# A change to a kernel

A Trainium2 kernel in Tile for eight cores. Each change is traced through the code before it is run; then its result is given, and at the end why.

## The reference

~~~python
import jax, jax.numpy as jnp
from jax import lax
import numpy as np
D_MODEL = 1024
BATCH = 1
SEQ = 1024
DEPTH = 1
DEC_BATCH = 1
DEC_SEQ = 256
PAST_LEN = 128
D_MIX = D_MODEL
D_CONV = D_MIX // 2
D_FOURIER = D_MIX - D_CONV
CONV_HEADS = 8
FOURIER_GROUPS = 8
FOURIER_GROUP_DIM = D_FOURIER // FOURIER_GROUPS
CONV_WIDTH = 3
CONV_PAD = (CONV_WIDTH - 1) // 2
D_IN = 3 * D_CONV + D_FOURIER
N_EXPERTS = 16
CAPACITY_FACTOR = 2
D_FF = 2816
EPS = 1e-6
kernel_name = "hybrid_conv_fourier_ec_encoder"
def rmsnorm(x, g):
    xf = x.astype(jnp.float32)
    var = jnp.mean(xf * xf, axis=-1, keepdims=True)
    return (xf * lax.rsqrt(var + EPS) * g.astype(jnp.float32)).astype(x.dtype)
def short_conv_mixer(u_b, u_c, u_x, conv_w):
    v = u_c * u_x
    s = v.shape[1]
    vp = jnp.pad(v, ((0, 0), (CONV_PAD, CONV_PAD), (0, 0)))
    y = conv_w[0] * vp[:, 0:s]
    for k in range(1, CONV_WIDTH):
        y = y + conv_w[k] * vp[:, k:k + s]
    return u_b * y
def fourier_mixer(u):
    bn, s, _ = u.shape
    ug = u.reshape(bn, s, FOURIER_GROUPS, FOURIER_GROUP_DIM).astype(jnp.float32)
    f = jnp.fft.fft2(ug, axes=(1, 3), norm="ortho")
    return jnp.real(f).reshape(bn, s, D_FOURIER).astype(u.dtype)
def expert_choice_moe(h, w_router, w_gate, w_up, w_down):
    bn, s, d = h.shape
    t = bn * s
    xt = h.reshape(t, d)
    logits = jnp.einsum("td,de->te", xt.astype(jnp.float32), w_router.astype(jnp.float32))
    aff = jax.nn.softmax(logits, axis=-1)
    cap = CAPACITY_FACTOR * t // N_EXPERTS
    gates, idx = lax.top_k(aff.T, cap)
    xe = jnp.take(xt, idx, axis=0)
    a = jnp.einsum("ecd,edf->ecf", xe, w_gate)
    b = jnp.einsum("ecd,edf->ecf", xe, w_up)
    ye = jnp.einsum("ecf,efd->ecd", jax.nn.silu(a) * b, w_down)
    ye = ye * gates[..., None].astype(ye.dtype)
    out = jnp.zeros_like(xt).at[idx.reshape(-1)].add(ye.reshape(-1, d))
    return out.reshape(bn, s, d)
def encoder_trunk(x, norm_mix, w_in, conv_w, g_conv, g_fourier, w_out,
                  norm_ffn, w_router, w_gate, w_up, w_down, norm_final):
    for l in range(DEPTH):
        h = rmsnorm(x, norm_mix[l])
        u = jnp.einsum("bsd,de->bse", h, w_in[l])
        u_b, u_c, u_x, u_f = jnp.split(u, [D_CONV, 2 * D_CONV, 3 * D_CONV], axis=-1)
        y_conv = rmsnorm(short_conv_mixer(u_b, u_c, u_x, conv_w[l]), g_conv[l])
        y_four = rmsnorm(fourier_mixer(u_f), g_fourier[l])
        y_mix = jnp.concatenate([y_conv, y_four], axis=-1)
        x = x + jnp.einsum("bse,ed->bsd", y_mix, w_out[l])
        x = x + expert_choice_moe(rmsnorm(x, norm_ffn[l]), w_router[l],
                                  w_gate[l], w_up[l], w_down[l])
    return rmsnorm(x, norm_final)
def setup_float32(seed: int = 0) -> dict:
    key = jax.random.key(0)
    ks = jax.random.split(key, 16)
    f32 = jnp.float32
    nrm = lambda k, shape, scale: jax.random.normal(k, shape, f32) * scale
    gain = lambda k, shape: 1.0 + 0.02 * jax.random.normal(k, shape, f32)
    return {
        "x_prompt": jax.random.normal(ks[0], (BATCH, SEQ, D_MODEL), f32),
        "x_sample": jax.random.normal(ks[1], (DEC_BATCH, DEC_SEQ, D_MODEL), f32),
        "norm_mix": gain(ks[2], (DEPTH, D_MODEL)),
        "w_in": nrm(ks[3], (DEPTH, D_MODEL, D_IN), D_MODEL ** -0.5),
        "conv_w": nrm(ks[4], (DEPTH, CONV_WIDTH, D_CONV), CONV_WIDTH ** -0.5),
        "g_conv": gain(ks[5], (DEPTH, D_CONV)),
        "g_fourier": gain(ks[6], (DEPTH, D_FOURIER)),
        "w_out": nrm(ks[7], (DEPTH, D_MIX, D_MODEL), D_MIX ** -0.5),
        "norm_ffn": gain(ks[8], (DEPTH, D_MODEL)),
        "w_router": nrm(ks[9], (DEPTH, D_MODEL, N_EXPERTS), D_MODEL ** -0.5),
        "w_gate": nrm(ks[10], (DEPTH, N_EXPERTS, D_MODEL, D_FF), D_MODEL ** -0.5),
        "w_up": nrm(ks[11], (DEPTH, N_EXPERTS, D_MODEL, D_FF), D_MODEL ** -0.5),
        "w_down": nrm(ks[12], (DEPTH, N_EXPERTS, D_FF, D_MODEL), D_FF ** -0.5),
        "norm_final": gain(ks[13], (D_MODEL,)),
    }
def reference_float32(x_prompt, x_sample, norm_mix, w_in, conv_w, g_conv, g_fourier, w_out,
              norm_ffn, w_router, w_gate, w_up, w_down, norm_final):
    y_prompt = encoder_trunk(x_prompt, norm_mix, w_in, conv_w, g_conv, g_fourier, w_out,
                             norm_ffn, w_router, w_gate, w_up, w_down, norm_final)
    y_sample = encoder_trunk(x_sample, norm_mix, w_in, conv_w, g_conv, g_fourier, w_out,
                             norm_ffn, w_router, w_gate, w_up, w_down, norm_final)
    return (y_prompt, y_sample)
_drawn_inputs = setup_float32
def setup_float32(seed=0):
    import zlib
    import numpy as np
    out = dict(_drawn_inputs(seed))
    spreads = {}
    factors = {'g_conv': 4.461, 'g_fourier': 4.509, 'norm_ffn': 5.091, 'norm_final': 2.739}
    for name, (base, spread) in spreads.items():
        noise = np.random.default_rng([zlib.crc32(name.encode()), seed]).standard_normal(out[name].shape)
        drawn = base * np.exp(spread * noise) if base else spread * noise
        out[name] = __import__('jax').numpy.asarray(drawn.astype(out[name].dtype))
    for name, factor in factors.items():
        out[name] = (out[name] * factor).astype(out[name].dtype)
    return out
def setup_inputs():
    return {k: jnp.asarray(v).astype(jnp.bfloat16) for k, v in setup_float32(0).items()}
def reference(**inputs):
    out = reference_float32(**{k: v.astype(jnp.float32) for k, v in inputs.items()})
    return jax.tree.map(lambda v: v.astype(jnp.bfloat16), out)
~~~

## The kernel

This version passes the check below. Parts that the changes do not touch are left out, as marked.

~~~python
import math
from contextlib import ExitStack
import ml_dtypes
import numpy as np
import concourse.bass as bass
from concourse import mybir
from concourse.libnrt import PhysicalAddress, get_dma_mask_from_physical, logical_to_physical_core_id
BF = mybir.dt.bfloat16
HF = mybir.dt.float16
F32 = mybir.dt.float32
ALU = mybir.AluOpType
ACTF = mybir.ActivationFunctionType
AX = mybir.AxisListType
EPS = 1e-6
MESH = ("core_a", "core_b", "hbm")
RING = 42
# ... lines 17 to 19 left out
def input_shard_spec():
    return {
        "w_gate": (None, MESH, None, None),
        "w_up": (None, MESH, None, None),
        "w_down": (None, MESH, None, None),
# ... lines 25 to 28 left out
def _bf(a):
    return np.ascontiguousarray(np.asarray(a, np.float64).astype(np.float32).astype(ml_dtypes.bfloat16))
def _hf(a):
    return np.ascontiguousarray(np.asarray(a, np.float64).astype(np.float16))
def _tables():
    c = np.arange(64)[:, None]
    d = np.arange(64)[None, :]
    t8 = np.zeros((64, 8, 2, 64))
    for r in range(8):
        ang = 2 * np.pi * (c * d / 64.0 + r / 8.0)
        t8[:, r, 0] = np.cos(ang) / 8.0
        t8[:, r, 1] = -np.sin(ang) / 8.0
    tr = np.zeros((128, 12, 128))
# ... lines 42 to 45 left out
    p = np.arange(128)[:, None]
    q = np.arange(128)[None, :]
    t2 = np.zeros((128, 8, 2, 128))
    for b in range(8):
        ph = 2 * np.pi * ((p * (b + 8 * q)) % 1024) / 1024.0
        t2[:, b, 0] = np.cos(ph)
        t2[:, b, 1] = np.sin(ph)
    ident = np.eye(128)
    iota = np.tile(np.arange(128)[None, :], (128, 1))
    iota_bd = -np.ones((128, 4, 32))
    for pp in range(128):
        iota_bd[pp, pp // 32] = np.arange(32)
    ssum = np.zeros((128, 128))
    for pp in range(128):
# ... lines 60 to 66 stand in the diff
    misc[:, 7] = np.arange(128) // 32 * 128
    misc[:, 8] = misc[:, 7] + 512
    misc[:, 9] = np.arange(128) // 32 * 32
    bones = np.zeros((128, 128))
    bones[:64, :64] = YS * YS / 512
    bones[64:, 64:] = 1.0 / 512
    cst = np.concatenate([ident, iota, iota_bd.reshape(128, 128), later, ssum, misc, bones], axis=1)
    return _hf(tr.reshape(128, 1536)), _hf(t2.reshape(128, 2048)), _bf(cst)
def kernel(tc, ins, outs):
    nc = tc.nc
    V, S, G, PE, SY = nc.vector, nc.scalar, nc.gpsimd, nc.tensor, nc.sync
    groups = [list(range(8))]
# ... lines 79 to 85 left out
    h2d = nc.dram_tensor("h2_rows", [1024, 1280], HF)
    es = ExitStack()
    with es:
        wp = es.enter_context(tc.sbuf_pool(name="wring", bufs=1))
        pp = es.enter_context(tc.sbuf_pool(name="pers", bufs=1))
        ps = es.enter_context(tc.psum_pool(name="ps", bufs=1))
        def bank(name):
            return ps.tile([128, 512], F32, name=name, tag="bank", bufs=5)
        def acc(name, i):
            return ps.tile([128, 512], F32, name=name, tag=f"acc{i}", bufs=1)
        chunks = [("w_in", q, c, kh) for q in (3, 1, 2, 0) for c in range(2) for kh in range(2)]
        for e in range(2):
            for fb in range(11):
                for wname in ("w_gate", "w_up"):
                    for kh in range(2):
                        chunks.append((wname, e, fb, kh))
            for hh in range(2):
                for jp in range(11):
                    chunks.append(("w_down", e, hh, jp))
        loaded = {}
        gate = {}
        loads = []
        state = {"next": 0}
        def load_next():
            i = state["next"]
            if i >= len(chunks):
                return
            state["next"] = i + 1
            w, e, a, b = chunks[i]
            pool, tag, bufs = wp, "w", RING
            if w == "w_down":
                t = pool.tile([128, 2, 512], BF, name=f"wt{i}", tag=tag, bufs=bufs)
                src = ins[w][0, e, b * 256 : (b + 1) * 256, a * 512 : (a + 1) * 512].rearrange("(j p) n -> p j n", p=128)
            elif w == "w_in":
                t = pool.tile([128, 4, 256], BF, name=f"wt{i}", tag=tag, bufs=bufs)
                src = w_in[0, b * 512 : (b + 1) * 512, e * 512 + a * 256 : e * 512 + (a + 1) * 256].rearrange("(k p) n -> p k n", p=128)
            else:
                t = pool.tile([128, 4, 256], BF, name=f"wt{i}", tag=tag, bufs=bufs)
                src = ins[w][0, e, b * 512 : (b + 1) * 512, a * 256 : (a + 1) * 256].rearrange("(k p) n -> p k n", p=128)
            throttled(SY.dma_start(out=t[:], in_=src))
            loaded[chunks[i]] = t
# ... lines 127 to 130 left out
            if gate and len(loads) <= gate["n"] + lim:
                after = gate["mm"]
            if after:
                tc.add_manual_dep(
                    d.ins,
                    after,
                    mybir.DependencyInfo(mybir.DependencyClass.Sync, mybir.DependencyReason.DATA),
                    reason="stream depth",
                )
        def open_stream(mm, lim):
# ... lines 141 to 147 stand in the diff
        gcols = pp.tile([128, 4, 8], F32, name="gcols")
        gfin = pp.tile([128, 1280], BF, name="gfin")
        wr = pp.tile([128, 8, 16], BF, name="wr")
        wr2 = pp.tile([128, 8, 2, 16], BF, name="wr2")
        x_own = pp.tile([128, 1280], BF, name="x_own")
        x1 = pp.tile([128, 1280], F32, name="x1")
        h2 = pp.tile([128, 1280], HF, name="h2")
# ... lines 155 to 162 stand in the diff
        w2send = pp.tile([128, 32], HF, name="w2send")
        w2all = pp.tile([128, 8, 32], HF, name="w2all")
        wo = pp.tile([128, 8, 1024], BF, name="wo", tag="big", bufs=1)
        ysx = pp.tile([128, 28, 128], BF, name="ysx", tag="mid", bufs=1)
        epst = pp.tile([128, 1], F32, name="epst")
        G.memset(epst[:], EPS)
        S.preload_act_table_set("natural_log_exp_and_others")
        def rsq(dst, src):
            S.activation(dst, src, ACTF.Ln, bias=epst[:])
            S.activation(dst, dst, ACTF.Exp, scale=-0.5)
        p1s = ExitStack()
        p1 = p1s.enter_context(tc.sbuf_pool(name="p1", bufs=1))
        uf = p1.tile([128, 8, 160], HF, name="uf")
        vr = p1.tile([64, 8, 160], HF, name="vr")
        br = p1.tile([64, 8, 160], HF, name="br")
        cc_es = ExitStack()
# ... lines 179 to 189 stand in the diff
        xsv = xs[0, :, :].rearrange("t (h j d) -> j t h d", h=2, j=4)
        def x_sample(eng, j):
            eng.dma_start(out=x_own[32 * j : 32 * j + 32, 1024:1280].rearrange("p (h d) -> p h d", h=2), in_=xsv[j])
        S.dma_start(out=cst[:].rearrange("p a b -> p (a b)"), in_=cst_d[:, :])
        for j, eng in enumerate((S, S, SY, G)):
            x_sample(eng, j)
        G.dma_start(out=growm[:], in_=ins["norm_mix"][0, :].rearrange("(k p) -> k p", p=128))
        for _ in range(12):
            load_next()
        trt = p1.tile([128, 12, 128], HF, name="trt")
        SY.dma_start(out=trt[:].rearrange("p a b -> p (a b)"), in_=tr_d[:, :])
        for _ in range(4):
            load_next()
        t2t = p1.tile([128, 8, 2, 128], HF, name="t2t")
        SY.dma_start(out=t2t[:].rearrange("p a b c -> p (a b c)"), in_=t2_d[:, :])
        cwr = p1.tile([3, 64], BF, name="cwr")
# ... lines 206 to 210 left out
        wos = p1.tile([128, 1024], BF, name="wos")
# ... lines 212 to 216 left out
        vp = p1.tile([64, 1026], HF, name="vp")
        vs = p1.tile([64, 258], HF, name="vs")
# ... lines 219 to 221 left out
        wz = pp.tile([128, 512], BF, name="wz")
# ... lines 223 to 225 left out
        ms_es = ExitStack()
        ms_es.enter_context(tc.manual_schedule(engines={mybir.EngineType.PE, mybir.EngineType.DVE, mybir.EngineType.Activation}))
        def warm(t, n):
            for _ in range(n):
# ... lines 230 to 232 left out
        xn = p1.tile([128, 1280], HF, name="xn")
        hT = p1.tile([128, 8, 160], HF, name="hT", tag="hT", bufs=1)
        ssumf = pp.tile([128, 128], F32, name="ssumf")
        warm(bank("wm"), 10)
        S.activation(junk[:, 0:1024], x_own[:, 0:1024], ACTF.Square, scale=1.0 / 32, accum_out=sst[:, 0:1])
        V.tensor_copy(identh[:], ident)
        V.tensor_copy(ssumf[:], ssum)
        rsq(rst[:, 0:1], sst[:, 0:1])
        V.tensor_scalar(xn[:, 0:1024], x_own[:, 0:1024], rst[:, 0:1], None, ALU.mult)
        ptx = [bank("ptx0"), bank("ptx1")]
        ptv = [t[:].bitcast(HF) for t in ptx]
        for h in range(2):
            for q in range(4):
                PE.transpose(ptv[h][:, q * 128 : (q + 1) * 128], xn[:, (4 * h + q) * 128 : (4 * h + q + 1) * 128], identh[:])
        V.scalar_tensor_tensor(h2[:, 1024:1280], x_own[:, 1024:1280], 1.0 / 1024, x_own[:, 1024:1280], ALU.mult, ALU.mult, accum_out=sst[:, 1:2])
        prb = bank("prb")
        PE.matmul(prb[:, 0:1], ssumf[:], sst[:, 1:2], start=True, stop=True)
        PE.transpose(prb[:].bitcast(BF)[:, 8:16], growm[:], ident[0:8, 0:8])
        rsq(rst[:, 1:2], prb[:, 0:1])
        V.tensor_copy(gcols[:, 0, :], prb[:].bitcast(BF)[:, 8:16])
        V.tensor_scalar(xn[:, 1024:1280], x_own[:, 1024:1280], rst[:, 1:2], None, ALU.mult)
        for h in range(2):
            PE.transpose(ptv[h][:, 512:640], xn[:, (8 + h) * 128 : (9 + h) * 128], identh[:])
        V.tensor_tensor(
            hT[:, 0:4, 0:128],
            ptv[0][:, 0:512].rearrange("p (k t) -> p k t", k=4),
            gmix[:, 0:4].unsqueeze(2).broadcast_to([128, 4, 128]),
# ... lines 260 to 278 left out
        def project(q):
            out = []
            for c in range(2):
                t = bank(f"pp{q}{c}")
                for kh in range(2):
                    for m in range(2):
                        for k in range(4):
                            mm = PE.matmul(
# ... lines 287 to 291 left out
                                skip_group_check=True,
# ... lines 293 to 295 left out
        def halves(t, c, dst):
            for hf in range(2):
                yield t[64 * hf : 64 * hf + 64, 0:320].rearrange("p (m t) -> p m t", m=2), dst[:, 4 * c + hf : 4 * c + 4 : 2, :], hf
        def send(dst, src, sem):
            return cc.remote_dma_broadcast_einops(dst, src, remote_sem=sem, rearrange="R p S c -> S p R c")
# ... lines 301 to 307 left out
        pf, _ = project(3)
# ... lines 309 to 321 left out
        pcq, _ = project(1)
        for c in range(2):
            S.activation(csb[:, c], pcq[c][:, 0:320], ACTF.Copy)
        pxq, _ = project(2)
# ... lines 326 to 329 left out
        cc.wait_inc(s_f, inc_f, acquire=[uf[0:64]])
# ... lines 331 to 337 left out
        def dft1(zt, b0):
            for a in range(4):
                for b in range(b0, b0 + 4):
                    PE.matmul(
# ... lines 342 to 346 left out
                        skip_group_check=True,
# ... lines 348 to 365 left out
        for _ in range(12):
# ... lines 367 to 374 left out
        cc.wait_inc(s_v, inc_v, acquire=[vr[:]])
# ... lines 376 to 392 left out
        cc.wait_inc(s_b, inc_b, acquire=[br[:]])
# ... lines 394 to 404 left out
        S.activation(
# ... lines 406 to 408 left out
            scale=1.0 / 16,
        )
        py = [bank("py0"), bank("py1")]
# ... lines 412 to 420 left out
        for h in range(2):
            S.activation(
# ... lines 423 to 425 left out
                scale=1.0 / 32,
            )
        inc = send(yr[:], ysend[:], s_y)
# ... lines 429 to 455 left out
        inc2 = cc.remote_dma_broadcast_einops(w2all[:], w2send[:], remote_sem=s_w, repeat="R p c -> S p R c")
        cc.wait_inc(s_w, inc2, acquire=[w2all[:]])
        cc.wait_inc(s_y, inc, acquire=[yr[:]])
# ... lines 459 to 461 left out
        ply, pss, pcs = acc("ply", 0), acc("pss", 1), acc("pcs0", 2)
        pA = [bank("pA0"), bank("pA1")]
        for blk in range(2):
            for k in range(8):
                for part in range(2):
                    PE.matmul(
# ... lines 468 to 472 left out
                        skip_group_check=True,
# ... lines 474 to 481 left out
        for _ in range(RING - 12):
# ... lines 483 to 495 left out
        def out_proj(h, between=None):
            for r in range(8):
                if r == 5 and between:
                    between()
                PE.matmul(
# ... lines 501 to 505 left out
                    skip_group_check=True,
                )
        out_proj(0)
        for r in range(8):
            for j in range(4):
                PE.matmul(
# ... lines 512 to 516 left out
                    tile_position=(0, 32 * j),
                    skip_group_check=True,
# ... lines 519 to 545 left out
        for blk in range(2):
            for r in range(8):
                for part in range(2):
                    PE.matmul(
# ... lines 550 to 554 left out
                        skip_group_check=True,
# ... lines 556 to 574 left out
        inc = cc.remote_dma_broadcast_einops(affc[:], affs[:], remote_sem=s_a, rearrange="R p S c -> S p R c")
# ... lines 576 to 580 left out
        inc2 = cc.remote_dma_broadcast_einops(
            h2d[:, :].rearrange("(r p) c -> r p c", r=8), h2[:], remote_sem=s_h, repeat="R p c -> S R p c"
        )
        cc.wait_inc(s_a, inc, acquire=[affc[:]])
        cc.wait_inc(s_h, inc2, acquire=[h2d[:, :]])
        p1s.close()
        p2 = es.enter_context(tc.sbuf_pool(name="p2", bufs=1, reuse_waits="tile"))
        rowb = [p2.tile([128, 1280], F32, name=f"rowb{e}", tag=f"rowb{e}", bufs=1) for e in range(2)]
        oh = p2.tile([128, 8, 128], HF, name="oh")
        ohs = p2.tile([128, 2, 128], HF, name="ohs")
        toks = p2.tile([128, 2], HF, name="toks")
        part = p2.tile([128, 1], F32, name="part")
        V.tensor_tensor(toks[:], cst[:, 5, 7:9], cst[:, 5, 6:7].broadcast_to([128, 2]), ALU.add)
        V.tensor_copy(part[:], cst[:, 5, 9:10])
        iota32 = iota[:, 0:32].unsqueeze(1).broadcast_to([128, 4, 32])
        tok = p2.tile([128, 8], HF, name="tok")
        G.iota(tok[:], pattern=[[128, 8]], base=0, channel_multiplier=1, allow_small_or_imprecise_dtypes=True)
        colq = p2.tile([128, 2, 2], F32, name="colq")
# ... lines 599 to 619 left out
        st = {}
        def fetch(index, lo, hi):
            st["fetch"] = G.indirect_dma_start(
                h2[:, lo:hi], None, h2d[:, :], bass.IndirectOffsetOnAxis(ap=index, axis=0), element_offset=lo
            )
        def ranks(e):
# ... lines 626 to 634 left out
            def diagonals(name, row, cols, n):
# ... lines 636 to 647 left out
                G.tensor_tensor(d[:, 0:n], d[:, 0:n], later.unsqueeze(1).broadcast_to([128, n, 128]), ALU.subtract)
# ... lines 649 to 654 left out
            def block(i, q, base, col, acc_dve):
                c0, n = 4 * q, 4
                cm = p2.tile([128, 512], BF, name=f"cm{e}{i}{q}", tag="cm", bufs=6)
                row = row0[:] if e == 0 and q == 0 else rowb[e][:, q * 512 : q * 512 + n * 128]
                d = i - c0
                lo = max(d, 0) * 128
                if i >= 4:
                    lo += 128
                elif d >= 0:
                    V.scalar_tensor_tensor(cm[:, lo : lo + 128], row[:, lo : lo + 128], col, later, ALU.subtract, ALU.is_lt)
                    lo += 128
                if lo < n * 128:
                    if acc_dve is not None:
                        V.tensor_scalar(cm[:, lo : n * 128], row[:, lo:], col, base, ALU.is_gt, ALU.add, accum_out=acc_dve)
                    else:
                        V.tensor_scalar(cm[:, lo : n * 128], row[:, lo:], col, None, ALU.is_gt)
                        S.activation(rjunk[:], cm[:, 0:512], ACTF.Copy, accum_out=rsb[:, i : i + 1])
                def counts():
                    for j in range(max(d, 0), n):
                        PE.matmul(
                            pcn[:, c0 + j : c0 + j + 1],
                            dg[1][:, j, :] if i >= 4 and j == d else cm[:, j * 128 : (j + 1) * 128],
                            ones1 if j == d else neg1,
                            start=(i == 0 and q == 0 and j == 0),
                            stop=(j == d),
                            skip_group_check=True,
                        )
                return counts
            def acol(i):
                return affc[:, i, e : e + 1]
# ... lines 685 to 688 left out
            for group in steps:
                if group[0] == (0, 1):
                    dg[1], dg_finish = diagonals("p", rowb[e][:, 512:1024], affc[:, 4:8, e], 4)
# ... lines 692 to 694 left out
                yield
# ... lines 696 to 699 left out
            V.tensor_tensor(rsa[:], rsa[:], rsb[:], ALU.add)
            srow = rowb[e][:, 1024:1280]
            dgs, dgs_finish = diagonals("s", srow, colq[:, :, e], 2)
            cms = p2.tile([128, 128], BF, name=f"cms{e}", tag="cms", bufs=1)
            V.tensor_scalar(cms[:], srow[:, 128:256], colq[:, 0, e : e + 1], 0.0, ALU.is_gt, ALU.add, accum_out=rss[:, 0:1])
            V.tensor_tensor(rank[:, :, e], pcn[:, 0:8], rsa[:], ALU.add)
            for i in range(8):
                V.tensor_scalar(oh[:, i, :], iota, rank[:, i, e : e + 1], None, ALU.is_equal)
            dgs_finish()
            yield
            ix = p2.tile([128, 2], mybir.dt.uint32, name=f"ix{e}")
            pix = bank("pix")
            for i in range(8):
                PE.matmul(pix[:, 0:1], oh[:, i, :], tok[:, i : i + 1], start=(i == 0), stop=(i == 7))
            S.activation(ix[:, 0:1], pix[:, 0:1], ACTF.Copy)
# ... lines 715 to 750 stand in the diff
            for h in range(2):
                pxv = px[h][:].bitcast(HF)
                for k in range(4):
                    PE.transpose(pxv[:, k * 128 : (k + 1) * 128], rows[:, (4 * h + k) * 128 : (4 * h + k + 1) * 128], identh[:])
                if h == 0:
                    V.tensor_tensor(
                        xeT[e][:, 0:4, 0:128],
                        pxv[:, 0:512].rearrange("p (k s) -> p k s", k=4),
                        gffn[:, 0:4].unsqueeze(2).broadcast_to([128, 4, 128]),
                        ALU.mult,
                    )
                else:
                    for k in range(4):
                        S.activation(
                            xeT[e][:, 4 + k, 0:128], pxv[:, k * 128 : (k + 1) * 128], ACTF.Copy, scale=gffn[:, 4 + k : 5 + k]
                        )
            pxsv = pxs[:].bitcast(HF)
            if e == 0:
                warm(wmb[0], 1)
            for k in range(2):
                PE.transpose(pxsv[:, k * 128 : (k + 1) * 128], rows[:, 1024 + k * 128 : 1024 + (k + 1) * 128], identh[:])
            V.tensor_tensor(
                xeT[e][:, :, 128:160],
                pxsv[:, 0:256].rearrange("p (k s) -> p k s", k=8),
                gffn.unsqueeze(2).broadcast_to([128, 8, 32]),
                ALU.mult,
            )
# ... lines 778 to 805 stand in the diff
                for j in range(2):
                    for k in range(8):
                        PE.matmul(
                            dst[:, j * 160 : (j + 1) * 160],
                            loaded[(w, e, fb, k // 4)][:, k % 4, j * 128 : (j + 1) * 128],
                            xeT[e][:, k, :],
                            start=(k == 0),
                            stop=(k == 7),
                        )
            sg = p2.tile([128, 320], F32, name=f"sg{e}{fb}", tag="sg", bufs=2)
            st["silu"] = S.activation(sg[:], pgt[:, 0:320], ACTF.Silu)
# ... lines 817 to 899 stand in the diff
            for j in range(4):
                SY.dma_start(
                    out=gfin[32 * j : 32 * j + 32, 1024:1280].rearrange("p (h d) -> p h d", h=2),
                    in_=nf[:].rearrange("(h j d) -> j h d", h=2, j=4)[j : j + 1].broadcast_to([32, 2, 128]),
                )
        for q, prw in enumerate(row_matmuls(0)):
            if q:
                row_copy(0, prw, q)
        row0 = prw[0]
        rk0, rk1 = ranks(0), ranks(1)
        wmb = [bank("wm")]
        rows1 = row_matmuls(1)
        for step in range(9):
            next(rk0)
            if 1 <= step < 6:
# ... lines 915 to 921 stand in the diff
        fetched(0)
        for fb in range(11):
# ... lines 924 to 968 stand in the diff
        fj = p2.tile([128, 512], BF, name="fj")
        def residual(lo, n, src, col):
            V.tensor_tensor(x2[:, lo : lo + n], src, x1[:, lo : lo + n], ALU.add)
# ... lines 972 to 991 stand in the diff
        S.activation(rs3[:, 0:1], ss3[:, 2:3], ACTF.Ln, bias=ss3[:, 4:5])
        S.activation(rs3[:, 0:1], rs3[:, 0:1], ACTF.Exp, scale=-0.5)
# ... lines 994 to 1000 stand in the diff
        osp = yeb[:, 0].rearrange("p r c -> p (r c)")[:, 0:2048].rearrange("p (s c) -> p s c", s=2)
        with tc.collective(replica_groups=groups, shared_outs=[oall, osam], sems=8) as cco:
            ET = mybir.EngineType
            for arm in tc.SwitchCoreId([ET.Pool, ET.SP, ET.Activation, ET.DVE]):
                me = arm.logical % 8
                phys = [logical_to_physical_core_id(arm.logical - me + r, arm.node_id_4) for r in range(8)]
                masks = [0] + [get_dma_mask_from_physical(phys[r], phys[0]) for r in range(1, 8)]
                if me:
                    pa = PhysicalAddress.from_phys(phys[0], node_id=arm.node_id_4)
                    to = dict(pid=pa.pnc, routing_id=pa.rid, dma_engine_mask=masks[me])
                    for j in range(4):
                        rows = slice(32 * (me % 4), 32 * (me % 4) + 32)
                        cco.remote_dma(
                            osam[rows, me // 4, 256 * j : 256 * j + 256],
                            osend[32 * j : 32 * j + 32, 1024:1280],
                            remote_sem=cco.sems[0],
                            **to,
                        )
                    cco.remote_dma(oall[:, me], osend[:, 0:1024], remote_sem=cco.sems[me], **to)
                else:
                    cco.wait_entry_barrier(synchronizes=[oall, osam])
                    cco.wait_inc(cco.sems[0], sum(4 * m.bit_count() for m in masks), acquire=[osam])
                    for r in range(1, 8):
                        cco.wait_inc(cco.sems[r], masks[r].bit_count(), acquire=[oall[:, r]])
                    SY.dma_start(out=outs[0][0, 0:128, :], in_=osend[:, 0:1024])
                    for j in range(4):
                        V.tensor_copy(osam[0:32, 0, 256 * j : 256 * j + 256], osend[32 * j : 32 * j + 32, 1024:1280])
# ... lines 1028 to 1035 left out
~~~

## The check

Each version is built for the chip and then run in the instruction-level simulator with its race detector on. The run must end, and the outputs must be finite and agree with the reference within bounds. A version can fail by a data race, a semaphore race, a deadlock, NaN or inf, wrong values, a read of memory that it has not written, or a refusal by the build. The simulator fills memory that was never written with NaN and refuses most reads of bytes that still belong to an earlier tile. Tile gives a tile its slot at its first write; tiles of one tag take their slots in the order in which the code first writes them, while other ready work may be reordered; a deadlock over slots is found when the kernel is built. The race detector takes semaphore waits and drains, with what follows from them, as order. Queue order serves between TensorE's matmuls and transposes, except in the row-tile case below; on another engine it does not order a compute instruction's write after an earlier compute instruction's read, whatever the distance. It also counts as data races, when nothing orders them, two engines on one PSUM bank and 32-partition quadrant, reads included; two matmuls from different row tiles of one tiling mode into one bank and quadrant; and two Pool instructions in which different Q7 cores both read or both write the same 16 partitions, the cores being counted from each operand's start partition. A wait on an engine's compute instruction covers its earlier compute instructions. Most reads of SBUF or PSUM bytes last written under another tensor's name are refused, padding included.

## Change 1, to the kernel above

~~~diff
--- before.py
+++ after.py
@@ -60,7 +60,6 @@
         ssum[pp, pp % 32 :: 32] = 1.0
     later = (np.arange(128)[:, None] < np.arange(128)[None, :]) * 1e-37
     misc = np.zeros((128, 128))
-    misc[np.arange(128), np.arange(128) // 32] = 1.0
     misc[:, 4] = 1.0
     misc[:, 5] = -1.0
     misc[:, 6] = np.arange(128) % 32
@@ -141,7 +140,7 @@
             gate["mm"], gate["n"], gate["lim"] = mm.ins.name, len(loads), lim
         cst = pp.tile([128, 7, 128], BF, name="cst")
         ident, iota, iota_bd, later, ssum = (cst[:, i, :] for i in range(5))
-        bmask, ones1, bones = cst[:, 5, 0:4], cst[:, 5, 4:5], cst[:, 6, :]
+        ones1, bones = cst[:, 5, 4:5], cst[:, 6, :]
         neg1 = cst[:, 5, 5:6]
         identh = pp.tile([128, 128], HF, name="identh")
         identf = pp.tile([128, 128], F32, name="identf")
@@ -155,8 +154,7 @@
         h2all = pp.tile([128, 8, 1280], HF, name="h2all")
         affs = pp.tile([128, 8, 4], F32, name="affs")
         affc = pp.tile([128, 8, 4], F32, name="affc")
-        rank = pp.tile([128, 8, 4], F32, name="rank")
-        rank_own = pp.tile([128, 8, 4], F32, name="rank_own")
+        rank = pp.tile([128, 8, 2], F32, name="rank")
         xeT = [pp.tile([128, 8, 160], HF, name=f"xeT{e}") for e in range(2)]
         ysend = pp.tile([128, 8, 160], HF, name="ysend")
         yr = pp.tile([128, 8, 160], HF, name="yr")
@@ -179,11 +177,11 @@
         cc = cc_es.enter_context(
             tc.collective(
                 replica_groups=groups,
-                shared_outs=[yr[:], h2d[:, :], w2all[:], affc[:], rank_own[:], uf[0:64], vr[:], br[:]],
-                sems=8,
+                shared_outs=[yr[:], h2d[:, :], w2all[:], affc[:], uf[0:64], vr[:], br[:]],
+                sems=7,
             )
         )
-        s_y, s_h, s_w, s_a, s_k, s_f, s_v, s_b = cc.sems
+        s_y, s_h, s_w, s_a, s_f, s_v, s_b = cc.sems
         grow = p1.tile([8, 4, 128], BF, name="grow")
         growm = p1.tile([8, 128], BF, name="growm")
         SY.dma_start(out=x_own[:, 0:1024], in_=xp[0, :, :])
@@ -715,36 +713,24 @@
             fetch(ix[:, 0:1], 0, 1024)
             for j, (c, w) in enumerate(((dgs[:, 0, :], ones1), (dgs[:, 1, :], ones1), (cms[:], neg1))):
                 PE.matmul(pcn[:, 8 + min(j, 1) : 9 + min(j, 1)], c, w, start=False, stop=(j != 1), skip_group_check=True)
-            rks = p2.tile([128, 2], F32, name=f"rks{e}")
+            rks = st["rks", e] = p2.tile([128, 2], F32, name=f"rks{e}")
             V.tensor_tensor(rks[:], pcn[:, 8:10], rss[:], ALU.add)
             for b in range(2):
                 V.tensor_scalar(ohs[:, b].rearrange("p (j s) -> p j s", j=4), iota32, rks[:, b : b + 1], None, ALU.is_equal)
-            rkm = p2.tile([128, 2, 4], BF, name=f"rkm{e}")
-            V.tensor_tensor(
-                rkm[:],
-                rks[:].unsqueeze(2).broadcast_to([128, 2, 4]),
-                bmask.unsqueeze(1).broadcast_to([128, 2, 4]),
-                ALU.mult,
-            )
-            yield
-            pixs = bank("pixs")
-            for b in range(2):
-                PE.matmul(pixs[:, 0:1], ohs[:, b, :], toks[:, b : b + 1], start=(b == 0), stop=(b == 1))
-            V.tensor_scalar(ix[:, 1:2], pixs[:, 0:1], part[:], None, ALU.add)
-            fetch(ix[:, 1:2], 1024, 1280)
-            prk = bank("prk")
-            PE.matmul(prk[:, 0:8], ssum, rkm[:].rearrange("p a b -> p (a b)"), start=True, stop=True)
-            V.tensor_copy(rank[:, :, 2 + e], prk[:, 0:8])
-        pieces = [[(0, 0, 512, 1), (1, 0, 512, 1)], [(0, 0, 512, 1), (1, 0, 256, 1), (1, 256, 256, 0)]]
-        h2v = h2all[:].bitcast(BF).rearrange("p r c -> p (r c)").rearrange("p (h r c) -> p h r c", h=2, r=8)
+        pieces = [(0, 0, 512, 128), (1, 0, 256, 128), (1, 256, 256, 0)]
         yeb = pp.tile([128, 2, 8, 640], BF, name="yeb", tag="big", bufs=1)
-        yebl = yeb[:, 1].rearrange("p r c -> p (r c)")
-        yebl = [yebl[:, a * 8 : b * 8].rearrange("p (r c) -> p r c", r=8) for a, b in ((0, 384), (384, 640))]
-        ysf, yrf = (t[:].bitcast(BF).rearrange("p r c -> p (r c)") for t in (ysend, yr))
-        yesend = [[ysf[:, 0:640], ysf[:, 640:1280]], [yrf[:, 0:640], yrf[:, 640:1024], yrf[:, 1024:1280]]]
-        cc2_es = ExitStack()
-        GT = [p2.tile([128, 8, 2, 128], HF, name=f"GT{k}", tag=f"rowb{k}", bufs=1) for k in range(2)]
-        Gm = pp.tile([128, 2, 8, 2, 128], HF, name="Gm", tag="mid", bufs=1)
+        def cut(flat):
+            return [flat[:, a * 8 : b * 8].rearrange("p (r c) -> p r c", r=8) for a, b in ((0, 640), (640, 1024), (1024, 1280))]
+        precv = cut(yeb[:].rearrange("p h r c -> p (h r c)"))
+        psend = cut(h2all[:].bitcast(BF).rearrange("p r c -> p (r c)"))
+        ye = [t[:].bitcast(BF).rearrange("p r c -> p (r c)")[:, 0:1024] for t in (ysend, yr)]
+        mid = pp.tile([128, 28, 128], HF, name="mid", tag="mid", bufs=1)
+        Gp = mid[:, 0:16].rearrange("p (e r) t -> p e r t", e=2)
+        Gs = mid[:, 16:20].rearrange("p (e b) t -> p e b t", e=2)
+        yes0 = p2.tile([128, 1024], BF, name="yes0")
+        yes = [yes0[:], mid[:, 20:28].bitcast(BF).rearrange("p a b -> p (a b)")]
+        GT = p2.tile([128, 8, 2, 128], HF, name="GT", tag="rowb0", bufs=1)
+        GTs = p2.tile([128, 2, 2, 128], HF, name="GTs", tag="rowb1", bufs=1)
         def fetched(e):
             rows = h2
             px, pxs = [bank("px0"), bank("px1")], bank("pxs")
@@ -778,28 +764,37 @@
             if e == 0:
                 warm(wmb[0], 2)
         def gate_build():
-            for k in range(2):
-                for q in range(2):
-                    for r in range(4 * q, 4 * q + 4):
-                        for e in range(2):
-                            c = 2 * k + e
-                            V.tensor_scalar(
-                                GT[k][:, r, e, :],
-                                iota if k == 0 else iota_bd,
-                                rank_own[:, r, c : c + 1],
-                                affs[:, r, c : c + 1],
-                                ALU.is_equal,
-                                ALU.mult,
-                            )
-                        if r % 2 == 1:
-                            yield
-                    pg = bank("pg")
-                    pgb = pg[:].bitcast(HF)
-                    for m in range(8):
-                        PE.transpose(pgb[:, m * 128 : (m + 1) * 128], GT[k][:, 4 * q + m // 2, m % 2, :], identh[:])
-                    V.tensor_copy(Gm[:, k, 4 * q : 4 * q + 4].rearrange("p a b c -> p (a b c)"), pgb[:, 0:1024])
+            for q in range(2):
+                for r in range(4 * q, 4 * q + 4):
+                    for e in range(2):
+                        V.tensor_scalar(
+                            GT[:, r, e, :], iota, rank[:, r, e : e + 1], affc[:, r, e : e + 1], ALU.is_equal, ALU.mult
+                        )
+                    if r % 2 == 1:
+                        yield
+                pg = bank("pg")
+                pgb = pg[:].bitcast(HF)
+                for m in range(8):
+                    PE.transpose(pgb[:, m * 128 : (m + 1) * 128], GT[:, 4 * q + m % 4, m // 4, :], identh[:])
+                V.tensor_copy(Gp[:, :, 4 * q : 4 * q + 4], pgb[:, 0:1024].rearrange("p (e r t) -> p e r t", e=2, r=4))
+            for e in range(2):
+                for b in range(2):
+                    V.tensor_scalar(
+                        GTs[:, e, b].rearrange("p (j s) -> p j s", j=4),
+                        iota32,
+                        st["rks", e][:, b : b + 1],
+                        colq[:, b, e : e + 1],
+                        ALU.is_equal,
+                        ALU.mult,
+                    )
+            yield
+            pg = bank("pg")
+            pgb = pg[:].bitcast(HF)
+            for m in range(4):
+                PE.transpose(pgb[:, m * 128 : (m + 1) * 128], GTs[:, m // 2, m % 2, :], identh[:])
+            V.tensor_copy(Gs.rearrange("p e b t -> p (e b t)"), pgb[:, 0:512])
+            yield
         hTs = [p2.tile([128, 22, 160], BF, name=f"ffT{e}", tag="ffT", bufs=2) for e in range(2)]
-        yeall = [[h2v[:, 0], h2v[:, 1]], [yeb[:, 0], *yebl]]
         def gate_up(e, fb):
             pgt, pup = bank("pgt"), bank("pup")
             for dst, w in ((pgt, "w_gate"), (pup, "w_up")):
@@ -817,83 +812,93 @@
             V.tensor_tensor(hTs[e][:, 2 * fb : 2 * fb + 2, :].rearrange("p a b -> p (a b)"), sg[:], pup[:, 0:320], ALU.mult)
             for _ in range(4):
                 load_next()
-        yspt = {}
-        def down_sample(e, halves):
-            for hh in halves:
-                pds = bank("pds")
-                for j in range(22):
-                    g = j % 4
-                    PE.matmul(
-                        pds[32 * g : 32 * g + 32, :],
-                        hTs[e][:, j, 128:160],
-                        loaded[("w_down", e, hh, j // 2)][:, j % 2, :],
-                        start=(j < 4),
-                        stop=(j >= 18),
-                        tile_position=(0, 32 * g),
-                    )
-                yspt[e, hh] = p2.tile([128, 512], BF, name=f"ysp{e}{hh}", tag="yesp", bufs=2)
-                S.activation(yspt[e, hh][:], pds[:], ACTF.Copy)
-        def fold(e, hh):
-            pq2 = bank("pq2")
-            for j in range(4):
+        def down_sample(e, hh):
+            pds = bank("pds")
+            for j in range(22):
+                g = j % 4
                 PE.matmul(
-                    pq2[32 * j : 32 * j + 32, 0:128],
-                    ssum[:, 0:32],
-                    yspt[e, hh][:, j * 128 : (j + 1) * 128],
-                    start=True,
-                    stop=True,
-                    tile_position=(0, 32 * j),
+                    pds[32 * g : 32 * g + 32, :],
+                    hTs[e][:, j, 128:160],
+                    loaded[("w_down", e, hh, j // 2)][:, j % 2, :],
+                    start=(j < 4),
+                    stop=(j >= 18),
+                    tile_position=(0, 32 * g),
                 )
-            n = pieces[e][hh][2]
-            S.activation(yesend[e][hh][:, n : n + 128], pq2[:, 0:128], ACTF.Copy)
-        def down(e, p):
-            hh, c0, n, _ = pieces[e][p]
+            S.activation(yes[e][:, hh * 512 : hh * 512 + 512], pds[:], ACTF.Copy)
+        def down(e, hh):
             pd = bank("pd")
             for j in range(22):
                 PE.matmul(
-                    pd[:, 0:n],
+                    pd[:],
                     hTs[e][:, j, 0:128],
-                    loaded[("w_down", e, hh, j // 2)][:, j % 2, c0 : c0 + n],
+                    loaded[("w_down", e, hh, j // 2)][:, j % 2, :],
                     start=(j == 0),
                     stop=(j == 21),
                 )
-            V.tensor_copy(yesend[e][p][:, 0:n], pd[:, 0:n])
-        def send_piece(e, p):
+            V.tensor_copy(ye[e][:, hh * 512 : hh * 512 + 512], pd[:])
+        def weigh(p):
+            hh, c0, n, _ = pieces[p]
+            lo = hh * 512 + c0
+            w = 512 // n
+            for i in range(8 // w):
+                t = bank("wt")
+                for r in range(w):
+                    for e in range(2):
+                        PE.matmul(
+                            t[:, r * n : (r + 1) * n],
+                            Gp[:, e, i * w + r, :],
+                            ye[e][:, lo : lo + n],
+                            start=(r == 0 and e == 0),
+                            stop=(e == 1),
+                            skip_group_check=True,
+                        )
+                dst, src = psend[p][:, i * w : (i + 1) * w, 0:n], t[:].rearrange("p (r c) -> p r c", r=w)
+                if i % 2:
+                    V.tensor_copy(dst, src)
+                else:
+                    S.activation(dst, src, ACTF.Copy)
+        def weigh_sample(p):
+            hh, _, n, _ = pieces[p]
+            for b in range(2):
+                t = bank("wts")
+                for j in range(4):
+                    for q in range(4):
+                        for e in range(2):
+                            PE.matmul(
+                                t[32 * j : 32 * j + 32, q * 128 : (q + 1) * 128],
+                                Gs[:, e, b, 32 * q : 32 * q + 32],
+                                yes[e][:, hh * 512 + j * 128 : hh * 512 + (j + 1) * 128],
+                                start=(q == 0 and e == 0),
+                                stop=(e == 1),
+                                tile_position=(0, 32 * j),
+                                skip_group_check=True,
+                            )
+                dst, src = psend[p][:, 4 * b : 4 * b + 4, n : n + 128], t[:].rearrange("p (r c) -> p r c", r=4)
+                if b:
+                    V.tensor_copy(dst, src)
+                else:
+                    S.activation(dst, src, ACTF.Copy)
+        def send_piece(p):
             cce = st["cc2"]
             sem = cce.sems[p]
-            inc = cce.remote_dma_broadcast_einops(yeall[e][p], yesend[e][p], remote_sem=sem, repeat="R p c -> S p R c")
-            cce.wait_inc(sem, inc, acquire=[yeall[e][p]])
+            inc = cce.remote_dma_broadcast_einops(precv[p], psend[p], remote_sem=sem, rearrange="R p S c -> S p R c")
+            cce.wait_inc(sem, inc, acquire=[precv[p]])
         pc = {}
-        def combine_sample(e, p):
-            hh, c0, n, _ = pieces[e][p]
-            for r in range(8):
+        def add_up(p):
+            hh, c0, n, ns = pieces[p]
+            if not pc:
+                pc[0], pc[1], pc["s"], pc[2] = acc("pc0", 0), acc("pc1", 1), acc("pcs", 2), bank("pc2")
+            for r in range(8 if ns else 0):
                 PE.matmul(
-                    pc[2][:, hh * 128 : (hh + 1) * 128],
-                    Gm[:, 1, r, e, :],
-                    yeall[e][p][:, r, n : n + 128],
-                    start=(e == 0 and r == 0 and hh == 0),
-                    stop=(e == 1 and r == 7),
+                    pc["s"][:, hh * 128 : (hh + 1) * 128],
+                    ident,
+                    precv[p][:, r, n : n + 128],
+                    start=(r == 0 and hh == 0),
+                    stop=(r == 7),
                     skip_group_check=True,
                 )
-        def combine_prompt(e, p):
-            hh, c0, n, _ = pieces[e][p]
-            w = 512 if hh == 0 else 256
-            if not pc:
-                pc[0], pc[1], pc[2], pc[3] = acc("pc0", 0), acc("pc1", 1), acc("pcs", 2), bank("pc3")
             for r in range(8):
-                for c in range(0, n, w):
-                    PE.matmul(
-                        pc[0 if hh == 0 else (1, 3)[(c0 + c) // 256]][:, 0:w],
-                        Gm[:, 0, r, e, :],
-                        yeall[e][p][:, r, c : c + w],
-                        start=(e == 0 and r == 0),
-                        stop=(e == 1 and r == 7),
-                        skip_group_check=True,
-                    )
-        def combine(e, p):
-            if pieces[e][p][3]:
-                combine_sample(e, p)
-            combine_prompt(e, p)
+                PE.matmul(pc[p][:, 0:n], ident, precv[p][:, r, 0:n], start=(r == 0), stop=(r == 7))
         nf = ins["norm_final"]
         def gfin_load():
             SY.dma_start(out=gfin[:, 0:1024], in_=nf[None, :].broadcast_to([128, 1024]))
@@ -915,7 +920,6 @@
                 prw1 = next(rows1)
         for q in range(3):
             row_copy(1, prw1, q)
-        gfin_load()
         for _ in rk0:
             pass
         warm(wmb[0], 8)
@@ -924,45 +928,32 @@
             next(rk1, None)
             gate_up(0, fb)
         fetched(1)
-        inc = cc.remote_dma_broadcast_einops(rank_own[:], rank[:], remote_sem=s_k, rearrange="R p S c -> S p R c")
-        cc.wait_inc(s_k, inc, acquire=[rank_own[:]])
         cc_es.close()
-        st["cc2"] = cc2_es.enter_context(
-            tc.collective(replica_groups=groups, shared_outs=yeall[0], sems=2)
-        )
-        down(0, 0)
-        down_sample(0, (0, 1))
-        for _ in range(11):
-            load_next()
-        fold(0, 0)
-        send_piece(0, 0)
-        down(0, 1)
-        for _ in range(11):
-            load_next()
-        fold(0, 1)
-        send_piece(0, 1)
+        cc2_es = ExitStack()
+        st["cc2"] = cc2_es.enter_context(tc.collective(replica_groups=groups, shared_outs=precv, sems=3))
+        for hh in range(2):
+            down(0, hh)
+            down_sample(0, hh)
+            for _ in range(11):
+                load_next()
         gb = gate_build()
         for fb in range(11):
             gate_up(1, fb)
             next(gb, None)
-            if fb in (6, 9):
-                combine_prompt(0, fb // 8)
-        cc2_es.close()
-        cc3_es = ExitStack()
-        st["cc2"] = cc3_es.enter_context(tc.collective(replica_groups=groups, shared_outs=yeall[1], sems=3))
         S.preload_act_table_set("natural_log_exp_and_others")
         down(1, 0)
-        down_sample(1, (0,))
-        combine_sample(0, 0)
+        down_sample(1, 0)
+        gfin_load()
+        weigh(0)
+        weigh_sample(0)
+        send_piece(0)
         down(1, 1)
-        fold(1, 0)
-        send_piece(1, 0)
-        down_sample(1, (1,))
-        combine_sample(0, 1)
-        fold(1, 1)
-        send_piece(1, 1)
-        down(1, 2)
-        send_piece(1, 2)
+        down_sample(1, 1)
+        weigh(1)
+        weigh_sample(1)
+        send_piece(1)
+        weigh(2)
+        send_piece(2)
         x2 = x1
         ss3 = p2.tile([128, 6], F32, name="ss3")
         rs3 = p2.tile([128, 2], F32, name="rs3")
@@ -972,20 +963,20 @@
             S.activation(fj[:, 0:n], x2[:, lo : lo + n], ACTF.Square, scale=1.0 / 32, accum_out=ss3[:, col : col + 1])
         def final_gain(lo, n):
             V.tensor_tensor(x2[:, lo : lo + n], x2[:, lo : lo + n], gfin[:, lo : lo + n], ALU.mult)
-        combine(1, 0)
+        add_up(0)
         residual(0, 512, pc[0][:], 0)
-        combine(1, 1)
-        residual(1024, 256, pc[2][:, 0:256], 3)
+        add_up(1)
+        residual(1024, 256, pc["s"][:, 0:256], 3)
         residual(512, 256, pc[1][:, 0:256], 1)
         final_gain(0, 512)
-        combine(1, 2)
+        add_up(2)
         final_gain(512, 256)
         V.scalar_tensor_tensor(ss3[:, 4:5], ss3[:, 0:1], EPS, ss3[:, 1:2], ALU.add, ALU.add)
         final_gain(1024, 256)
         pq3 = bank("pq3")
         PE.matmul(pq3[:, 0:1], ssumf[:], ss3[:, 3:4], start=True, stop=True)
         rsq(rs3[:, 1:2], pq3[:, 0:1])
-        residual(768, 256, pc[3][:, 0:256], 2)
+        residual(768, 256, pc[2][:, 0:256], 2)
         osend = h2[:].bitcast(BF)
         V.tensor_scalar(osend[:, 1024:1280], x2[:, 1024:1280], rs3[:, 1:2], None, ALU.mult)
         final_gain(768, 256)
@@ -994,7 +985,7 @@
         V.tensor_scalar(osend[:, 0:768], x2[:, 0:768], rs3[:, 0:1], None, ALU.mult)
         S.activation(osend[:, 768:1024], x2[:, 768:1024], ACTF.Copy, scale=rs3[:, 0:1])
         ms_es.close()
-        cc3_es.close()
+        cc2_es.close()
         of = h2all[:].bitcast(BF).rearrange("p r c -> p (r c)")
         oall = of[:, 0:8192].rearrange("p (r c) -> p r c", r=8)
         osam = of[:, 8192:10240].rearrange("p (s c) -> p s c", s=2)
~~~

### Trace

1. Hunks in order.
- `_tables`: drops the `misc` block-mask line.
- Constants: `bmask` goes. `rank` becomes `[128, 8, 2]` F32 and `rank_own` is dropped.
- First collective: `rank_own[:]` leaves `shared_outs`; sems go 8 to 7 and `s_k` leaves the unpacking.
- `ranks`: `rks` is kept in `st["rks", e]`. Removed: `rkm`, one `yield`, the `pixs` bank with its two matmuls, the write of `ix[:, 1:2]`, `fetch(ix[:, 1:2], 1024, 1280)`, `prk` and the copy into `rank[:, :, 2 + e]`.
- New views: `precv` on `yeb`, `psend` on `h2all`, `ye` on `ysend`/`yr`, `mid` (tag "mid"), `yes0`, `GT`/`GTs` (tags rowb0/rowb1).
- `gate_build`, `down_sample`, `down`, `weigh`, `weigh_sample`, `send_piece`, `add_up` are rewritten.
- Schedule: the rank exchange goes, `gfin_load` moves, one second collective has 3 sems.
- Tail: `combine` becomes `add_up`; `cc2_es.close()` replaces `cc3_es.close()`.

2. Semaphores. Seven names unpack seven sems, and `s_k` was used only at the removed rank exchange. `send_piece(p)` uses `cce.sems[p]` for p = 0, 1, 2, once each, with one `wait_inc` each. No two of these three sends share a semaphore, so an increment from another piece cannot satisfy a wait.

3. Rank and gates. `rank[:, :, e]` is written by `V.tensor_tensor(rank[:, :, e], pcn[:, 0:8], rsa[:], ALU.add)`, so two columns suffice. `gate_build` reads `rank[:, r, e]` and `affc[:, r, e]`, r = 0..7. `ranks` uses the same `affc[:, i, e : e + 1]`, so token block and expert match. In the first q the transposes m = 0..7 take `GT[:, m % 4, m // 4]`, so output block m is (e = m//4, r = m%4), as the copy's `(e r t)` view needs; q = 1 shifts r by 4. The yields number 2 + 2 + 1 + 1 = 6, within the 11 `next(gb, None)` calls. The sample gates compare `iota32` with `rks` and multiply by `colq`. These are consistent.

4. Shapes. `mid` has 28 blocks: 16 for `Gp`, 4 for `Gs`, and 8 × 128 = 1024 elements for `yes[1]`. `cut` makes 8 × 640, 8 × 384 and 8 × 256, which total 10240 = `yeb`'s 2·8·640 and `h2all`'s 8·1280. `pieces` fill 512+128, 256+128 and 256, every byte. `GT` takes 2·8·2·128 = 4096 bytes and `GTs` 1024, inside the 5120-byte rowb slots. `yes0` adds 2048 bytes while the two 1024-byte "yesp" slots go, and `rkm` goes too.

5. PSUM in `weigh`. For p = 0, w = 1: each of 8 banks gets e = 0 with start, e = 1 with stop. For p = 1, w = 2: r = 0, e = 0 starts and clears the bank's bits; r = 1, e = 0 has no start, finds clear bits in columns 256..511 and overwrites; e = 1 adds. That is the two-groups-in-one-bank idiom the Trainium skill's PSUM page gives.

6. PSUM in `weigh_sample`. Each j writes its own 32-partition quadrant. `start=(q == 0 and e == 0)` clears that quadrant only, and q = 1..3 then overwrite clear columns. Operands have 128 rows, so these are column tiles, not row tiles. Gate columns 32q..32q+31 for block b correspond to the slice of core 4b + q, which matches `4 * b + q` in `psend`, and j gives the feature quarter.

7. `add_up`. p = 0 writes `pc["s"]` columns 0..127 with start at r = 0; p = 1 writes 128..255 without a start and finds the bits cleared by p = 0. `pc[0]`, `pc[1]` and `pc[2]` each start at r = 0. Eight contributions summed by `ident` give the sum over cores, each already summed over both experts. The arithmetic of the combine holds.

8. Removed block in `ranks`: who now gathers the sample rows? Before, `ix[:, 1:2]` received the slot-to-token index from `ohs` and `toks`, and `fetch(ix[:, 1:2], 1024, 1280)` gathered sample rows from `h2d` into `h2[:, 1024:1280]`. After the change the only printed fetch is `fetch(ix[:, 0:1], 0, 1024)`, which writes columns 0..1023. The hunk's count of 24 new lines agrees with the lines shown, so the fetch is not hidden in context. `ohs` is computed and has no printed reader.

9. Effect. `fetched(e)` is unchanged: `PE.transpose(pxsv[...], rows[:, 1024 + k * 128 : ...], identh[:])` with `rows = h2`. For k = 0, 1 it reads `h2[:, 1024:1280]`. These bytes were written under `h2` before the exchange (`accum_out=sst[:, 1:2]` writes them, and the send `h2[:]` to `h2d` reads them whole), so the read is neither unwritten nor foreign: no NaN. They hold this core's own 32 sample tokens, not the expert's chosen ones. Both experts, e = 0 and e = 1, get those same 32 rows in `xeT[e][:, :, 128:160]`.

10. `Gs` still puts slot s on the token ranked s. So sample expert outputs for the wrong tokens are added to the chosen tokens. With `norm_ffn` scaled by 5.091 the expert term is a large part of `y_sample`. The values are finite and wrong on every core, except where a slot happens to match.

11. Does the removed `yield` break the build? `next(rk0)` has no default and is called 9 times, with one yield fewer now. The number of groups in `steps` and any yields in the left-out lines are not printed. 10 yields of `rk0` before would leave 9 and be safe, 9 would leave 8 and raise StopIteration. This is not decided by the printed lines.

12. Reuse. `ysend`/`yr` get `down`'s output after the first collective closes; `psend` writes `h2all`, whose earlier role as the receive buffer of `yeall[0]` is gone. The `osend` view of `h2` is written after `fetched(1)`'s reads, with Tile tracking tile accesses. No unordered pair appears.

13. Weighing: the missing sample gather is certain and finite, and applies on every schedule. The generator count is an unproved build risk. The forecast is that the run ends and the sample output is compared as wrong values.

Verdict before the run: it gives wrong values (chance of passing: 4 in 100).

### Result

The version gave wrong values.

~~~text
AssertionError: relative error 1.336804e+00 > 2e-2
assert 1.3368038425111064 < 0.02
~~~

## Trying a fix

Steps 8 to 10 found this fault: the relative error 1.336804e+00 against 2e-2 fits sample rows never gathered. The index in `ix[:, 1:2]` and its `fetch` must return, reading `ohs` and `toks`; the removed `rkm` and `prk` served only the rank exchange and stay out.

~~~diff
--- before.py
+++ after.py
@@ -718,4 +718,10 @@
             for b in range(2):
                 V.tensor_scalar(ohs[:, b].rearrange("p (j s) -> p j s", j=4), iota32, rks[:, b : b + 1], None, ALU.is_equal)
+            yield
+            pixs = bank("pixs")
+            for b in range(2):
+                PE.matmul(pixs[:, 0:1], ohs[:, b, :], toks[:, b : b + 1], start=(b == 0), stop=(b == 1))
+            V.tensor_scalar(ix[:, 1:2], pixs[:, 0:1], part[:], None, ALU.add)
+            fetch(ix[:, 1:2], 1024, 1280)
         pieces = [(0, 0, 512, 128), (1, 0, 256, 128), (1, 256, 256, 0)]
         yeb = pp.tile([128, 2, 8, 640], BF, name="yeb", tag="big", bufs=1)
~~~

Each slot of `xeT[e][:, :, 128:160]` again holds the token that `Gs` weights, since both come from `rks`. The restored `yield` returns the generators to the segment count of the passing kernel, and `ix` already has its second column. The patch adds one rotating bank per expert, as before the change. The remaining risk is a second fault in the new combine, whose layouts recount correctly, or rounding of the per-core sums to BF, so a pass is likely. Chance of passing: 88 in 100.

The patched version passed the check.

The pass confirms that the missing sample gather was the fault and that no second fault that the check can see hid behind it; the patched version was not run on a chip. The patch cures the fault and gives up nothing of the removed rank exchange. The `yield` was not tried alone, so the run does not prove it necessary. "One rotating bank per expert, as before the change" is inexact: the kernel before took two there, `pixs` and `prk`.

## Why change 1 failed

The deciding rule is dataflow in the code: selected rows must be gathered before the expert reads them, by the same ranks that later scatter its output. Before the change `fetch(ix[:, 1:2], 1024, 1280)` kept that rule for the sample columns of `h2`. A chip would compute the same kind of wrong values, since no order or timing is involved.

The trace in hindsight. The forecast was right. Steps 8 to 10 decided it: the missing fetch, the unchanged reader, and the rank-based scatter.

Step 5 is false in "each of 8 banks": `weigh(0)` makes eight tiles, but tag "bank" has `bufs=5`, so they share five slots; the accumulation argument stands.

Step 11's doubt about StopIteration is settled: the failing version built and ran as far as the comparison. The step rested on the left-out groups of `steps`.

Step 9 is false where it says that `accum_out=sst[:, 1:2]` writes these bytes: that operand writes `sst`, and the instruction's output operand `h2[:, 1024:1280]` writes them. Its own-token contents also rest on left-out lines, since the printed early write to `h2[:, 1024:1280]` stores scaled squares; the identity is likely, not shown. The patched version passed with the gather restored, which bears out that the rest of the new combine holds.

To carry over. When a change removes lines that write buffers, list every buffer they wrote and check that each remaining reader, here `fetched`, still gets the values it needs. Lines that prepare a removed exchange can stand beside a gather that must stay.
